# A change to a kernel

A Trainium2 kernel in Tile. Each change is traced through the code before it is run; then its result is given, and at the end why.

## The inputs

From the reference program:

~~~python
D_MODEL = 1024
BATCH = 1
SEQ = 256
DEPTH = 2
GRID_W = 64
MEM_LEN = 256
HEAD_DIM = 64
DA_HEADS = 4
DA_VDIM = 2 * HEAD_DIM
DA_QK = DA_HEADS * 2 * HEAD_DIM
DA_V = DA_HEADS * DA_VDIM
Q_BLOCK = 128
NA_HEADS = 8
NA_W = NA_HEADS * HEAD_DIM
NA_WIN_ROWS = 8
NA_WIN_COLS = 16
NA_QCOLS = 16
NA_KCOLS = 32
SC_W = 512
SC_K = 3
N_BRANCH = 3
BRANCH_W = 512
IN_SPLITS = (DA_QK, DA_QK, DA_V, NA_W, NA_W, NA_W, SC_W, SC_W, SC_W, N_BRANCH * D_MODEL)
IN_COLS = 7680
XA_HEADS = 4
XA_DIM = D_MODEL // XA_HEADS
D_FF = 2816
FFN_K = 3
ROPE_THETA = 10000.0
LN_EPS = 1e-5
DEPTH_2 = 1
N_MEM = 256
MAX_POS_OFFSET = 1024
BLOCK = 128
RMS_EPS = 1e-6
NEG_INF = -1e30
MLA_HEADS = 8
MLA_NOPE = 64
MLA_ROPE = 32
MLA_V = 64
MLA_QK_DIM = MLA_NOPE + MLA_ROPE
MLA_Q_RANK = 384
MLA_KV_RANK = 256
MLA_WIDTH = MLA_HEADS * MLA_V
DIL_PAIRS = ((128, 1), (512, 4), (2048, 16))
DIL_GROUPS = 3
DIL_HEADS_PER_GROUP = 4
DIL_HEADS = DIL_GROUPS * DIL_HEADS_PER_GROUP
DIL_HEAD_DIM = 128
MEM_HEADS = 4
def setup_inputs(seed=0):
    out = dict(first_inputs(seed))
    for name, value in second_inputs(seed + 1).items():
        if name != "x":
            out[name + "_2"] = value
    return out
def setup_inputs(seed=0):
    import zlib
    import numpy as np
    out = dict(_drawn_inputs(seed))
    spreads = {}
    factors = {'lam_q1': 4.107,
     'lam_q2': 3.223,
     'lam_k2': 4.772,
     'subln_g': 8.0,
     'rpb': 23.43,
     'ffn_conv_b': 8.0,
     'mla_q_norm_2': 9.408,
     'g_mem_2': 3.516,
     'conv_b_2': 6.963,
     'mla_kv_norm_2': 2.877}
    for name, (base, spread) in spreads.items():
        noise = np.random.default_rng([zlib.crc32(name.encode()), seed]).standard_normal(out[name].shape)
        drawn = base * np.exp(spread * noise) if base else spread * noise
        out[name] = __import__('jax').numpy.asarray(drawn.astype(out[name].dtype))
    for name, factor in factors.items():
        out[name] = (out[name] * factor).astype(out[name].dtype)
    return out
~~~

## The kernel

This version passes the check below. Parts that the changes do not touch are left out, as marked.

~~~python
import math
from contextlib import ExitStack
import numpy as np
import concourse.bacc as bacc
import concourse.bass as bass
import concourse.tile as tile
from concourse import mybir
from concourse.bass_utils import run_bass_kernel_spmd
from concourse.masks import make_identity
F32 = mybir.dt.float32
F32R = mybir.dt.float32r
I32 = mybir.dt.int32
# ... lines 13 to 16 left out
P = 128
D = 1024
S = 256
DEPTH = 2
KT = D // P
D_FF = 2816
FT = D_FF // P
# ... lines 24 to 52 left out
    def cols(name, src, sel, c0, nf, kt=None):
# ... lines 54 to 99 left out
        for h2 in range(2):
# ... lines 101 to 202 left out
RING = 6
# ... lines 204 to 210 stand in the diff
    def __getattr__(self, n):
# ... lines 212 to 214 left out
    def __getitem__(self, k):
# ... lines 216 to 222 stand in the diff
    def __init__(self, tc=None, a=None, out=None, order=None, ctx=None):
        self.dry = order is None
        self.order = [] if self.dry else order
# ... lines 226 to 232 stand in the diff
            self.cp = self.wp = self.xp = self.up = self.sp = self.ps = d
            return
        self.tc, self.nc, self.a, self.out = tc, tc.nc, a, out
        pool = lambda name, **k: ctx.enter_context(tc.tile_pool(name=name, bufs=1, **k))
# ... lines 237 to 239 left out
        self.up = pool("units")
# ... lines 241 to 245 left out
    def name(self, s):
        self.n += 1
        return f"{s}_{self.n}"
    def unit(self, dt=F32, name="u"):
# ... lines 250 to 256 stand in the diff
            return False
        n0 = self.n_load
        while self.n_load - n0 < most:
# ... lines 260 to 267 left out
    def split_weights(self, most=99):
# ... lines 269 to 272 left out
        while self.n_split - n0 < most:
# ... lines 274 to 278 left out
            src = self.ws[j // 2][:, (j % 2) * 1024:(j % 2) * 1024 + n]
# ... lines 280 to 286 stand in the diff
    def prefetch(self):
        while self.load_weights() or self.split_weights():
            pass
    def piece(self, key):
        i = self.i
        self.i += 1
        if self.dry:
# ... lines 294 to 302 stand in the diff
            self.freed[i] = True
            self.wt.pop(i)
    def spawn(self, gen, gap=GAP):
        th = Thread(gen, 0)
        self.pending.append((th, gap))
        return th
# ... lines 309 to 315 stand in the diff
            self.admit = self.t + gap
        for th in list(self.threads):
            if th.wake <= self.t:
                try:
                    th.wake = self.t + next(th.gen)
# ... lines 321 to 326 stand in the diff
        return [t.value for t in ths]
# ... lines 328 to 332 left out
    def split(self, src, hi, lo, scale=None):
# ... lines 334 to 348 stand in the diff
            w, i = self.piece(key)
            for f in range(nf):
                for k in range(kt):
                    c = (f * kt + k) * P
                    self.mm3(b[:, g * S:(g + 1) * S], [t[:, c:c + P] for t in w], x[k], k == 0, k == kt - 1)
                g += 1
            self.free(i)
            self.tick()
        return b
    def tok_piece(self, w, banks, x, k0, nk, nk_all, tt, nb):
        for k in range(nk):
            for b, bank in enumerate(banks):
                c = (k * len(banks) + b) * nb
# ... lines 362 to 367 stand in the diff
        for c, key in enumerate(keys):
            w, i = self.piece(key)
            if c < head:
                self.tok_piece(w, banks[0], x, c * nk, nk, nk_all, 0, nb)
                held.append((w, i))
                if c == head - 1:
                    if between is not None:
                        between()
                    for h, (w, i) in enumerate(held):
                        self.tok_piece(w, banks[1], x, h * nk, nk, nk_all, 1, nb)
                        self.free(i)
                        if h % 2:
                            self.tick()
                continue
            for tt in range(2):
                self.tok_piece(w, banks[tt], x, c * nk, nk, nk_all, tt, nb)
            self.free(i)
# ... lines 385 to 390 stand in the diff
        get = lambda k: x[k]() if callable(x[k]) else x[k]
# ... lines 392 to 397 stand in the diff
                self.free(i)
                self.tick()
            else:
                self.tok_piece(w, banks[0], xs, c, 1, n, 0, 512)
                held.append((c, xs, w, i))
# ... lines 403 to 414 stand in the diff
        return [[self.unit(F32R, "y"), self.unit(F32R, "y")] for _ in range(n // 2)]
    def new_xT(self):
        return [self.xp.tile([P, KT, S], F32R, tag=f"xT{j}", bufs=1, name=self.name("xT")) for j in range(2)]
    def ktiles(self, xT):
        return [[t[:, k, :] for t in xT] for k in range(KT)]
    def rstd(self, src, mul, eps, n=1):
# ... lines 421 to 430 left out
    def sumsq(self, src, acc, n, bias=0.0):
# ... lines 432 to 452 left out
    def to_T(self, x, tt, xT):
        for j in range(2):
            b = self.bank("tr")
            for k in range(4):
# ... lines 457 to 462 stand in the diff
            for k in range(4):
                self.nc.tensor.transpose(b[:, k * P:(k + 1) * P], x[:, (4 * j + k) * P:(4 * j + k + 1) * P], self.ident)
# ... lines 465 to 470 stand in the diff
                     True, True)
# ... lines 472 to 474 left out
    def exps(self, b, segs, bias=None):
# ... lines 476 to 478 left out
        if bias is None:
            nc.vector.tensor_reduce(m, b.rearrange("p (s n) -> p s n", s=2), AX.X, ALU.max, negate=True)
            src = b
# ... lines 482 to 494 left out
    def p_transpose(self, p):
        b = self.bank("pT")
        for qt in range(2):
# ... lines 498 to 508 stand in the diff
        (h0, l0), (h1, l1) = v
# ... lines 510 to 514 left out
# ... lines 515 to 528 stand in the diff
    def setup(self):
        nc, cp = self.nc, self.cp
        self.ident = cp.tile([P, P], F32, name="ident")
        if not self.dry:
# ... lines 533 to 539 left out
        self.pv = {n: self.pv_t[:, o:o + w] for n, (o, w) in PV_OFF.items()}
# ... lines 541 to 566 left out
    def positions(self):
# ... lines 568 to 572 left out
        for tt in range(2):
# ... lines 574 to 596 left out
        yield 1
        yield from self.q_table()
    def q_table(self):
# ... lines 600 to 605 stand in the diff
# ... lines 606 to 610 left out
            yield 1
            for tt in range(2):
# ... lines 613 to 618 stand in the diff
# ... lines 619 to 621 left out
        A, B = v3(ab[0]), v3(ab[1])
        parts = []
        for (u, v, op) in ((A, B, ALU.subtract), (B, A, ALU.add)):
            t1, t2 = self.unit(), self.unit()
            nc.vector.tensor_tensor(v3(t1), u, cos, ALU.mult)
# ... lines 627 to 636 stand in the diff
# ... lines 637 to 644 left out
# ... lines 645 to 650 stand in the diff
        nc.vector.tensor_scalar(d1, d1, self.nlam[:, l:l + 1], None, ALU.mult)
        self.normalise(e0, d0, FULL)
        for j, (c, n) in enumerate(FULL):
# ... lines 654 to 661 stand in the diff
# ... lines 662 to 667 left out
        on = self.unit()
# ... lines 669 to 679 stand in the diff
        bias = []
        for j in range(2):
            t = self.unit(F32, "bias")
            nc.sync.dma_start(t, self.a["nab"][l, 2 * hp + j].rearrange("p a k -> p (a k)"))
            bias.append(t)
# ... lines 685 to 690 stand in the diff
                self.mm3(o[:, j * S:(j + 1) * S], [t[:, hp * P:(hp + 1) * P] for t in vn[kt]],
                         [t[:, kt * S:(kt + 1) * S] for t in pT[j]], kt == 0, kt == 1)
# ... lines 693 to 698 stand in the diff
        while live:
            n = 1
            for j in list(live):
# ... lines 702 to 709 left out
    def mixer(self, l, xT, between):
        nc = self.nc
        key = lambda n, f: f"{n}{l}.{f}"
# ... lines 713 to 732 stand in the diff
                nc.vector.tensor_scalar(cv[:, s0:s0 + S], pr[:, s0:s0 + S], w3[:, 1, ft:ft + 1], None, ALU.mult)
                nc.vector.scalar_tensor_tensor(cv[:, s0 + 1:s0 + S], pr[:, s0:s0 + S - 1], w3[:, 0, ft:ft + 1],
                                               cv[:, s0 + 1:s0 + S], ALU.mult, ALU.add)
                nc.vector.scalar_tensor_tensor(cv[:, s0:s0 + S - 1], pr[:, s0 + 1:s0 + S], w3[:, 2, ft:ft + 1],
# ... lines 737 to 746 stand in the diff
                               lambda b, j: f"br{l}.{b}.{j}")
    def gate_merge(self, xT, ys, branch, ths, gkey, bkey, bias=None):
        nc = self.nc
        merged = []
        for j2 in range(2):
            m = [None, None]
            ts_ = {}
            for i in range(3):
                for p in range(2):
# ... lines 756 to 758 left out
                    if bias is None:
                        nc.scalar.activation(t, g, AF.Tanh, scale=0.5)
                    else:
                        for f in range(2):
# ... lines 763 to 768 stand in the diff
            for i in range(3):
                for p in range(2):
# ... lines 771 to 776 stand in the diff
                        nc.vector.tensor_tensor(m[p], m[p], t, ALU.add)
            for p in range(2):
                merged.append(self.split_unit(m[p], 0.5))
        return self.utiles(merged)
    def load_memT(self, first=False):
# ... lines 782 to 793 left out
# ... lines 794 to 799 stand in the diff
# ... lines 800 to 802 left out
                self.tick()
# ... lines 804 to 815 stand in the diff
            self.free(i)
            self.tick()
            if c < 7:
# ... lines 819 to 824 stand in the diff
            for qt in range(2):
                for f in range(2):
                    self.mm3(b[:, qt * S:(qt + 1) * S], [t[:, f * S + qt * P:f * S + (qt + 1) * P] for t in q],
# ... lines 828 to 844 stand in the diff
            h = k // 2
            if h not in oT:
                for hh in ((0, 1) if h == 0 else (2, 3)):
                    if hh not in oT:
# ... lines 849 to 899 stand in the diff
# ... lines 900 to 903 left out
    def mem2_T(self, mk):
        for tt in range(2):
# ... lines 906 to 911 left out
# ... lines 912 to 921 stand in the diff
# ... lines 922 to 924 left out
                self.tick()
# ... lines 926 to 937 stand in the diff
            self.free(i)
            self.tick()
# ... lines 940 to 952 stand in the diff
            nc.scalar.activation(c[:, :336], cb[tt][0][:, :336], AF.Copy)
            nc.scalar.activation(c[:, 336:672], cb[tt][1][:, :336], AF.Copy)
            ss = self.small(2)
            self.sumsq(c[:, :384], ss[:, 0:1], 384)
# ... lines 957 to 962 stand in the diff
            t, r = self.small(2), self.small(2)
            nc.vector.tensor_scalar(t[:, 0:1], ss[:, 0:1], 1.0 / 384, RMS_EPS, ALU.mult, ALU.add)
            nc.vector.tensor_scalar(t[:, 1:2], ss[:, 1:2], 1.0 / 256, RMS_EPS, ALU.mult, ALU.add)
            nc.gpsimd.tensor_tensor(r, t, self.mhalf[:, :2], ALU.pow)
            kr = c[:, 640:672]
# ... lines 968 to 975 left out
            nc.vector.tensor_tensor(kk[:, 0, 1], kk[:, 0, 1], tm[:, 16:], ALU.add)
            for j in range(1, 4):
                nc.vector.tensor_copy(kk[:, j], kk[:, 0])
# ... lines 979 to 985 stand in the diff
                nc.tensor.transpose(b[:, k * P:(k + 1) * P], c[:, k * P:(k + 1) * P], self.ident)
            for k in range(2):
                nc.tensor.transpose(b3[:, k * P:(k + 1) * P], c[:, 384 + k * P:384 + (k + 1) * P], self.ident)
            nc.tensor.transpose(krb[:, tt * P:(tt + 1) * P], c[:, 672:800], self.ident)
            o = slice(tt * P, (tt + 1) * P)
            for k in range(3):
# ... lines 992 to 998 stand in the diff
        ckT, krT = st["ckT"], st["krT"]
# ... lines 1000 to 1005 stand in the diff
                self.mm3(b[:, :S], [t[:, c:c + P] for t in w], ckT[k], k == 0, k == 1)
            kh, kl = self.unit(F32R), self.unit(F32R)
            for j in range(2):
# ... lines 1009 to 1011 left out
# ... lines 1012 to 1032 stand in the diff
            for k in range(3):
                c = (j * 3 + k) * P
                self.mm3(b[:, j * S:(j + 1) * S], [t[:, c:c + P] for t in w], st["cqT"][k], k == 0, k == 2)
        self.free(i)
# ... lines 1037 to 1042 stand in the diff
    def mla_pair(self, hp, q, st, y):
        gens = []
        for j in range(2):
            sl = slice(j * S, (j + 1) * S)
            gens.append(self.softmax_T(lambda b, sl=sl: self.scores_tri(b, [t[:, sl] for t in q],
# ... lines 1048 to 1053 stand in the diff
                        pT[j], True, True)
# ... lines 1055 to 1063 stand in the diff
            bias.append(t)
# ... lines 1065 to 1067 left out
            bs.append(b)
# ... lines 1069 to 1074 stand in the diff
        while not all(d.done for d in deps):
            yield 1
# ... lines 1077 to 1091 left out
            self.normalise(es[g], f3[:, 2 * g:2 * g + 2], TRI)
# ... lines 1093 to 1113 stand in the diff
        cb = self.c_product(xT, between)
# ... lines 1115 to 1132 stand in the diff
                    self.mla_kv(st)
                hp = {(0, 1): 0, (0, 2): 1, (1, 0): 2, (1, 1): 3}.get((h2, g))
                if hp is not None:
                    ths.append(self.spawn(self.mla_pair(hp, self.mla_q(hp, st), st, y_mla[hp])))
            ths += [self.spawn(self.dil_merge(2 * h2 + f, f, dst, dvs, y_dil[2 * h2 + f], deps)) for f in range(2)]
# ... lines 1138 to 1143 stand in the diff
            for b in range(3 * c, min(3 * c + 3, 16)):
# ... lines 1145 to 1148 left out
        for c in range(6):
            w, i = self.piece(f"c.{c}")
            if c < 4:
                go(c, w, 0)
                held.append((c, w, i))
                if c == 3:
                    between()
                    for (c_, w, i) in held:
                        go(c_, w, 1)
                        self.free(i)
                        if c_ % 2:
                            self.tick()
# ... lines 1161 to 1179 left out
    def run(self, upto=None):
# ... lines 1181 to 1184 left out
        for tt in range(2):
# ... lines 1186 to 1193 left out
        xT = self.new_xT()
        step(fill, 2)
        self.setup_rest()
        for tt in range(2):
# ... lines 1198 to 1258 left out
        self.out_product([f"wo.{k}" for k in range(8)], merged, self.rms_after(x, g, res))
        x, xT = res["x"], res["xT"]
        res["between"]()
# ... lines 1262 to 1268 stand in the diff
    def out_ln(self, keys, hT, x, rows, fill, n):
        res = {}
        self.out_product(keys, hT, self.ln_after(x, rows, res, fill, n))
        return res["x"], res["xT"], res["between"]
    def ln_after(self, x, rows, res, fill, n, last=False):
        res["x"] = [None, None]
        def tail(tt, xn):
            if last:
# ... lines 1277 to 1283 stand in the diff
                res["n0"] = self.rms_scale(y) if last else y
                return
            for _ in range(1):
                next(fill, None)
# ... lines 1288 to 1293 stand in the diff
                next(fill, None)
            res["between"] = lambda: tail(1, n1)
        return after
    def rms_after(self, x, g, res):
# ... lines 1298 to 1305 stand in the diff
                res["n0"] = n
                return
            res["xT"] = self.new_xT()
            tail(0, res["n0"])
            res["between"] = lambda: tail(1, n)
        return after
    def store(self, x):
        for tt in range(2):
# ... lines 1314 to 1335 left out
~~~

## The check

Each version is built for the chip and then run in the instruction-level simulator with its race detector on. The run must end, and the outputs must be finite and agree with the reference within bounds. A version can fail by a data race, a semaphore race, a deadlock, NaN or inf, wrong values, a read of memory that it has not written, or a refusal by the build. The simulator fills memory that was never written with NaN and refuses most reads of bytes that still belong to an earlier tile. Tile gives a tile its slot at its first write; tiles of one tag take their slots in the order in which the code first writes them, while other ready work may be reordered; a deadlock over slots is found when the kernel is built.

## Change 1, to the kernel above

~~~diff
--- before.py
+++ after.py
@@ -204,7 +204,7 @@
 STAGE = 2
 AHEAD = 5
 TAIL = 4
-UNITS = 42
+UNITS = 41
 NTHREADS = 4
 GAP = 2
 class Dry:
@@ -216,7 +216,7 @@
         return self
 class Thread:
     def __init__(self, gen, wake):
-        self.gen, self.wake, self.done, self.value = gen, wake, False, None
+        self.gen, self.wake, self.done, self.value, self.queued = gen, wake, False, None, True
 FULL = ((0, S), (S, S))
 TRI = ((0, P), (P, S))
 class Net:
@@ -226,7 +226,7 @@
         self.n = 0
         self.i = 0
         self.t = 0
-        self.threads, self.pending, self.admit = [], [], 0
+        self.threads, self.pending, self.admit, self.late, self.live = [], [], 0, [], 0
         if self.dry:
             d = Dry()
             self.tc = self.nc = self.a = self.out = d
@@ -250,7 +250,18 @@
         return self.up.tile([P, 512], dt, tag="u", bufs=UNITS, name=self.name(name))
     def small(self, n=2):
         return self.sp.tile([P, 8], F32, tag="s", bufs=40, name=self.name("s"))[:, :n]
+    def need(self, n):
+        while self.live + n > 7:
+            yield 1
+    def room(self, n):
+        while self.live + n > 8:
+            self.tick()
+    def drop(self, *banks):
+        def f():
+            self.live -= len(banks)
+        self.late.append(f)
     def bank(self, name="b"):
+        self.live += 1
         return self.ps.tile([P, 512], F32, tag="b", bufs=8, name=self.name(name))
     def load_weights(self, most=99):
         if self.dry:
@@ -280,7 +291,7 @@
             wh = self.wp.tile([P, 1024], F32R, tag="wh", bufs=RING, name=self.name("wh"))[:, :n]
             wl = self.wp.tile([P, 1024], F32R, tag="wl", bufs=RING, name=self.name("wl"))[:, :n]
             nc.scalar.activation(wh, src, AF.Copy)
-            nc.vector.tensor_tensor(wl, src, wh.bitcast(F32), ALU.subtract)
+            self.late.append(lambda wl=wl, src=src, wh=wh: nc.vector.tensor_tensor(wl, src, wh.bitcast(F32), ALU.subtract))
             self.wt[j] = (wh, wl)
             self.n_split += 1
         return self.n_split > n0
@@ -294,9 +305,9 @@
             self.order.append(key)
             return (self.nc, self.nc), i
         assert self.order[i] == key, (i, key, self.order[i])
-        self.i = i
-        self.prefetch()
-        self.i = i + 1
+        if i >= self.n_split:
+            self.prefetch()
+        self.flush()
         return self.wt[i], i
     def free(self, i):
         if not self.dry:
@@ -309,7 +320,7 @@
     def tick(self):
         self.t += 1
         self.prefetch()
-        if self.pending and len(self.threads) < NTHREADS and self.t >= self.admit:
+        if self.pending and sum(th.queued for th in self.threads) < NTHREADS and self.t >= self.admit:
             th, gap = self.pending.pop(0)
             th.wake = self.t
             self.threads.append(th)
@@ -321,6 +332,16 @@
                 except StopIteration as e:
                     th.done, th.value = True, e.value
                     self.threads.remove(th)
+        self.flush()
+    def flush(self):
+        for f in self.late:
+            f()
+        self.late = []
+    def start(self, gen):
+        th = Thread(gen, 0)
+        th.queued = False
+        self.threads.append(th)
+        return th
     def join(self, *ths):
         while not all(t.done for t in ths):
             self.tick()
@@ -334,15 +355,22 @@
         nc = self.nc
         if scale is None:
             nc.scalar.activation(hi, src, AF.Copy)
-            nc.vector.tensor_tensor(lo, src, hi.bitcast(F32), ALU.subtract)
+            self.late.append(lambda: nc.vector.tensor_tensor(lo, src, hi.bitcast(F32), ALU.subtract))
         else:
             nc.scalar.activation(hi, src, AF.Copy, scale=scale)
-            nc.vector.scalar_tensor_tensor(lo, src, scale, hi.bitcast(F32), ALU.mult, ALU.subtract)
+            self.late.append(lambda: nc.vector.scalar_tensor_tensor(lo, src, scale, hi.bitcast(F32), ALU.mult,
+                                                                    ALU.subtract))
+    def feat_unit(self, keys, x, scale=None):
+        b = self.feat(keys, x)
+        r = self.split_unit(b, scale)
+        self.drop(b)
+        return r
     def split_unit(self, src, scale=None, n=512):
         hi, lo = self.unit(F32R, "hi"), self.unit(F32R, "lo")
         self.split(src, hi[:, :n], lo[:, :n], scale)
         return hi, lo
     def feat(self, keys, x, kt=KT, nf=1):
+        self.room(1)
         b = self.bank("f")
         g = 0
         for key in keys:
@@ -362,6 +390,7 @@
                 self.mm3(bank[:, :nb], [t[:, tt * P:(tt + 1) * P] for t in x[k0 + k]], [t[:, c:c + nb] for t in w],
                          k0 + k == 0, k0 + k == nk_all - 1)
     def token(self, keys, x, nk, nblk, nb=512, head=0, between=None):
+        self.room(2 * nblk)
         banks = [[self.bank("t") for _ in range(nblk)] for _ in range(2)]
         nk_all = nk * len(keys)
         held = []
@@ -385,6 +414,7 @@
             self.tick()
         return banks
     def out_product(self, keys, x, after):
+        self.room(4)
         banks = [[self.bank("o") for _ in range(2)] for _ in range(2)]
         n = len(keys)
         held = []
@@ -392,6 +422,7 @@
         for c, key in enumerate(keys):
             w, i = self.piece(key)
             xs = {c: get(c)}
+            self.flush()
             if c < n - TAIL:
                 for tt in range(2):
                     self.tok_piece(w, banks[tt], xs, c, 1, n, tt, 512)
@@ -403,12 +434,13 @@
                 if len(held) == 2:
                     self.tick()
         after(0, banks[0])
+        self.drop(*banks[0])
         for j, (c, xs, w, i) in enumerate(held):
             self.tok_piece(w, banks[1], xs, c, 1, n, 1, 512)
             self.free(i)
             if j % 2:
                 self.tick()
-        after(1, banks[1])
+        after(1, banks[1], lambda: self.drop(*banks[1]))
     def utiles(self, units):
         return [[t[:, f * S:(f + 1) * S] for t in u] for u in units for f in range(2)]
     def new_y(self, n=4):
@@ -457,6 +489,7 @@
                 self.nc.tensor.transpose(b[:, k * P:(k + 1) * P], x[:, (4 * j + k) * P:(4 * j + k + 1) * P], self.ident)
             sl = [t[:, 4 * j:4 * j + 4, tt * P:(tt + 1) * P] for t in xT]
             self.split(b.rearrange("p (k t) -> p k t", k=4), sl[0], sl[1])
+            self.drop(b)
     def to_T_gain(self, x, tt, xk, gain):
         for j in range(2):
             b = self.bank("tr")
@@ -465,6 +498,7 @@
             for k in range(4):
                 hi, lo = [t[:, tt * P:(tt + 1) * P] for t in xk[4 * j + k]]
                 self.split(b[:, k * P:(k + 1) * P], hi, lo, gain[:, 4 * j + k:4 * j + k + 1])
+            self.drop(b)
     def scores(self, out, q, k, rows=slice(0, P)):
         for qt in range(2):
             self.mm3(out[:, qt * S:(qt + 1) * S], [t[rows, qt * P:(qt + 1) * P] for t in q], [t[rows, :] for t in k],
@@ -498,11 +532,13 @@
             for kt in range(2):
                 self.nc.tensor.transpose(b[:, kt * S + qt * P:kt * S + (qt + 1) * P],
                                          p[:, qt * S + kt * P:qt * S + (kt + 1) * P], self.ident)
+        self.drop(b)
         return self.split_unit(b)
     def p_transpose_tri(self, p):
         b = self.bank("pT")
         for dst, src in ((0, 0), (P, P), (S, S)):
             self.nc.tensor.transpose(b[:, dst:dst + P], p[:, src:src + P], self.ident)
+        self.drop(b)
         return self.split_unit(b[:, :384], n=384)
     def pv_tri(self, o, v, pT, first, last):
         mm = self.nc.tensor.matmul
@@ -515,14 +551,17 @@
         mm(o, lhsT=h0, rhs=pl[:, :S], start=False, stop=False)
         mm(o, lhsT=l0, rhs=ph[:, :S], start=False, stop=last)
     def softmax_T(self, score, segs, bias=None):
+        yield from self.need(1)
         b = self.bank("s")
         score(b)
         yield 1
         e, m, den = self.exps(b, segs, bias)
+        self.drop(b)
         yield 1
         self.nc.vector.reciprocal(den, den)
         self.normalise(e, den, segs)
         yield 1
+        yield from self.need(1)
         pT = self.p_transpose(e) if segs is FULL else self.p_transpose_tri(e)
         yield 1
         return pT
@@ -600,6 +639,7 @@
         nc, cp = self.nc, self.cp
         self.qtab = []
         for odd in range(2):
+            yield from self.need(1)
             b = self.bank("qt")
             tok = self.unit(F32, "tok").rearrange("p (s n) -> p s n", s=4)
             for tt in range(2):
@@ -613,6 +653,7 @@
                 nc.tensor.transpose(b[:, tt * P:(tt + 1) * P], tok[:, tt], self.ident)
             t = cp.tile([P, S], F32, name=f"qtab{odd}")
             nc.scalar.activation(t, b[:, :S], AF.Copy)
+            self.drop(b)
             self.qtab.append(t)
     def rope_parts(self, ab, scale):
         nc = self.nc
@@ -627,10 +668,12 @@
             nc.vector.tensor_tensor(v3(t2), v, sin, ALU.mult)
             nc.vector.tensor_tensor(t1, t1, t2, op)
             parts.append(self.split_unit(t1, scale))
+        self.drop(*ab)
         return parts
     def diff_head(self, l, h, qa, ka, va, y):
         nc = self.nc
         bs = []
+        yield from self.need(2)
         for m in range(2):
             b = self.bank("s")
             c = (h % 2) * 2 + m
@@ -645,6 +688,7 @@
             bs.append(b)
         yield 1
         (e0, _, d0), (e1, _, d1) = [self.exps(b, FULL) for b in bs]
+        self.drop(*bs)
         yield 1
         nc.vector.reciprocal(d0, d0)
         nc.vector.reciprocal(d1, d1)
@@ -654,8 +698,10 @@
             nc.vector.scalar_tensor_tensor(e0[:, c:c + n], e1[:, c:c + n], d1[:, j:j + 1], e0[:, c:c + n],
                                            ALU.mult, ALU.add)
         yield 1
+        yield from self.need(1)
         pT = self.p_transpose(e0)
         yield 1
+        yield from self.need(1)
         o = self.bank("o")
         for qt in range(2):
             for kt in range(2):
@@ -669,11 +715,14 @@
         yield 1
         for qt in range(2):
             nc.vector.tensor_scalar(on[:, qt * P:(qt + 1) * P], o[:, qt * P:(qt + 1) * P], r[:, qt:qt + 1], None, ALU.mult)
-        yield 1
+        self.drop(o)
+        yield 1
+        yield from self.need(1)
         b = self.bank("oT")
         for qt in range(2):
             nc.tensor.transpose(b[:, qt * P:(qt + 1) * P], on[:, qt * P:(qt + 1) * P], self.ident)
         self.split(b[:, :S], *y, self.sub[:, l:l + 1])
+        self.drop(b)
     def na_pair(self, l, hp, q, k, vn, y):
         nc = self.nc
         f = slice((hp % 2) * S, (hp % 2 + 1) * S)
@@ -685,6 +734,7 @@
         gens = [self.softmax_T(lambda b, j=j: self.scores(b, [t[:, f] for t in q], [t[:, f] for t in k],
                                                           slice(64 * j, 64 * j + 64)), FULL, bias[j]) for j in range(2)]
         pT = yield from self.both(gens)
+        yield from self.need(1)
         o = self.bank("o")
         for j in range(2):
             for kt in range(2):
@@ -693,6 +743,7 @@
         for j in range(2):
             rs = slice(64 * j, 64 * j + 64)
             self.split(o[rs, j * S:(j + 1) * S], y[0][rs], y[1][rs])
+        self.drop(o)
     def both(self, gens):
         res = [None] * len(gens)
         live = list(range(len(gens)))
@@ -713,20 +764,23 @@
         vb = self.token([key("v", k) for k in range(8)], xT, 1, 2, head=4, between=between)
         va = [self.split_unit(vb[tt][0]) for tt in range(2)]
         vn = [self.split_unit(vb[tt][1]) for tt in range(2)]
+        self.drop(*vb[0], *vb[1])
         two = lambda n, c: [key(n, 2 * c), key(n, 2 * c + 1)]
         ka = self.rope_parts([self.feat(two("ka", c), xT) for c in range(2)], None)
         qa = self.rope_parts([self.feat(two("qa", c), xT) for c in range(2)], 0.125)
         yau, ybu, ycu = self.new_y(), self.new_y(), self.new_y()
         ya, yb = self.utiles(yau), self.utiles(ybu)
         ths = [self.spawn(self.diff_head(l, h, qa, ka, va, ya[h])) for h in range(4)]
-        w3 = self.pv[f"scw{l}"].rearrange("p (k f) -> p k f", k=3) if not self.dry else self.nc
+        w3 = self.pvec(f"scw{l}", 3)
         def conv(c):
             gc = self.feat(two("gc", c), xT)
             gs = self.unit()
             nc.scalar.activation(gs, gc, AF.Copy)
+            self.drop(gc)
             hc = self.feat(two("hc", c), xT)
             pr, cv = self.unit(), self.unit()
             nc.vector.tensor_tensor(pr, hc, gs, ALU.mult)
+            self.drop(hc)
             for f in range(2):
                 ft = 2 * c + f
                 s0 = f * S
@@ -737,10 +791,11 @@
                                                cv[:, s0:s0 + S - 1], ALU.mult, ALU.add)
             gb = self.feat(two("gb", c), xT)
             nc.vector.tensor_tensor(cv, gb, cv, ALU.mult)
+            self.drop(gb)
             self.split(cv, *ycu[c])
         for c in range(2):
-            k = self.split_unit(self.feat(two("kb", c), xT))
-            q = self.split_unit(self.feat(two("qb", c), xT), 0.125)
+            k = self.feat_unit(two("kb", c), xT)
+            q = self.feat_unit(two("qb", c), xT, 0.125)
             ths += [self.spawn(self.na_pair(l, 2 * c + f, q, k, vn, yb[2 * c + f])) for f in range(2)]
             conv(c)
         return self.gate_merge(xT, [self.utiles(ycu), ya, yb], (2, 0, 1), ths, lambda b, f: f"g{l}.{b}.{f}",
@@ -763,6 +818,7 @@
                             col = branch[i] * 8 + 2 * j + f
                             nc.scalar.activation(t[:, f * S:(f + 1) * S], g[:, f * S:(f + 1) * S], AF.Tanh, scale=0.5,
                                                  bias=bias[:, col:col + 1])
+                    self.drop(g)
                     ts_[i, p] = t
             if j2 == 0:
                 self.join(*ths)
@@ -771,6 +827,7 @@
                     bk = self.feat([bkey(branch[i], 2 * j2 + p)], ys[i], kt=4, nf=2)
                     t = ts_[i, p]
                     nc.vector.scalar_tensor_tensor(t, t, 1.0, bk, ALU.add, ALU.mult)
+                    self.drop(bk)
                     if i == 0:
                         m[p] = t
                     else:
@@ -794,6 +851,7 @@
         return self.utiles(mh)
     def xa_k(self, l, mT, ks):
         for c in range(4):
+            self.room(1)
             b = self.bank("k")
             for f in range(2):
                 w, i = self.piece(f"xk{l}.{2 * c + f}")
@@ -804,12 +862,14 @@
                 if f == 0:
                     yield
             ks.append(self.split_unit(b))
+            self.drop(b)
             yield
     def xa_v(self, l, mT, vs):
         banks = None
         for c in range(8):
             w, i = self.piece(f"xv{l}.{c}")
             if banks is None:
+                self.room(4)
                 banks = [[self.bank("v") for _ in range(2)] for _ in range(2)]
             for tt in range(2):
                 self.tok_piece(w, banks[tt], mT, c, 1, 8, tt, 512)
@@ -819,6 +879,7 @@
                 yield
         for tt in range(2):
             vs.append([self.split_unit(banks[tt][h]) for h in range(2)])
+            self.drop(*banks[tt])
         yield
     def xa_head(self, h, q, ks):
         def score(b):
@@ -828,17 +889,19 @@
                              [t[:, f * S:(f + 1) * S] for t in ks[h]], f == 0, f == 1)
         return self.softmax_T(score, FULL)
     def xa_out(self, h, pT, vs):
+        self.room(1)
         o = self.bank("o")
         for f in range(2):
             for kt in range(2):
                 c0 = (h % 2) * 256 + f * P
                 self.mm3(o[:, f * S:(f + 1) * S], [t[:, c0:c0 + P] for t in vs[kt][h // 2]],
                          [t[:, kt * S:(kt + 1) * S] for t in pT], kt == 0, kt == 1)
+        self.drop(o)
         return self.split_unit(o)
     def cross(self, l, xT, ks, vs, after):
         ths = []
         for h in range(4):
-            q = self.split_unit(self.feat([f"xq{l}.{2 * h + f}" for f in range(2)], xT), 1.0 / 16)
+            q = self.feat_unit([f"xq{l}.{2 * h + f}" for f in range(2)], xT, 1.0 / 16)
             ths.append(self.spawn(self.xa_head(h, q, ks)))
         oT = {}
         def get(k):
@@ -849,51 +912,61 @@
                         oT[hh] = self.utiles([self.xa_out(hh, self.join(ths[hh])[0], vs)])
             return oT[h][k % 2]
         self.out_product([f"xo{l}.{k}" for k in range(8)], [lambda k=k: get(k) for k in range(8)], after)
-    def conv_taps(self, out, src, w, taps, bias):
-        nc = self.nc
-        nc.scalar.activation(out, src, AF.Identity, scale=w[0], bias=bias)
-        for sh, wj in zip(taps[1:], w[1:]):
+    def fa(self, name="fa"):
+        return self.up.tile([P, S], F32, tag="fa", bufs=8, name=self.name(name))
+    def conv_taps(self, out, src, w, taps):
+        for sh, wj in zip(taps, w):
             if sh < 0:
                 o, i = out[:, -sh:], src[:, :S + sh]
             else:
                 o, i = out[:, :S - sh], src[:, sh:]
-            nc.vector.scalar_tensor_tensor(o, i, wj, o, ALU.mult, ALU.add)
-    def silu_mul(self, a, u):
-        nc = self.nc
-        t = self.up.tile([P, S], F32, tag="ft", bufs=3, name=self.name("ft"))
-        nc.scalar.activation(t, a, AF.Tanh, scale=0.5)
-        nc.vector.scalar_tensor_tensor(t, t, 1.0, a, ALU.add, ALU.mult)
-        nc.vector.scalar_tensor_tensor(t, t, 0.5, u, ALU.mult, ALU.mult)
-        h = self.unit(F32R, "h")
+            self.nc.vector.scalar_tensor_tensor(o, i, wj, o, ALU.mult, ALU.add)
+    def ffn_tile(self, b, convs, taps, h):
+        nc = self.nc
+        zs = []
+        for c, w, bias in convs:
+            z = self.fa()
+            nc.scalar.activation(z, b[:, c:c + S], AF.Identity, scale=w[0], bias=bias)
+            zs.append(z)
+        yield 1
+        for z, (c, w, bias) in zip(zs, convs):
+            self.conv_taps(z, b[:, c:c + S], w[1:], taps[1:])
+        yield 1
+        t = self.fa("ft")
+        nc.scalar.activation(t, zs[0], AF.Tanh, scale=0.5)
+        yield 1
+        nc.vector.scalar_tensor_tensor(t, t, 1.0, zs[0], ALU.add, ALU.mult)
+        other = zs[1] if len(zs) > 1 else b[:, :S]
+        nc.vector.scalar_tensor_tensor(t, t, 0.5, other, ALU.mult, ALU.mult)
+        self.drop(b)
+        yield 1
         self.split(t, h[:, :S], h[:, S:])
-        return h
-    def fa(self):
-        return self.up.tile([P, S], F32, tag="fa", bufs=4, name=self.name("fa"))
+    def ffn(self, xT, after, up, down, convs, taps):
+        hs, ths = [], []
+        for f in range(FT):
+            b = self.feat([up(f, "u"), up(f, "g")], xT)
+            h = self.unit(F32R, "h")
+            ths.append(self.start(self.ffn_tile(b, convs(f), taps, h)))
+            hs.append(h)
+        def get(k):
+            if k >= FT - 6:
+                self.join(ths[k])
+                self.flush()
+            return hs[k][:, :S], hs[k][:, S:]
+        self.out_product([down(k) for k in range(FT)], [lambda k=k: get(k) for k in range(FT)], after)
+    def pvec(self, name, n):
+        if self.dry:
+            return self.nc
+        return self.pv[name].rearrange("p (k f) -> p k f", k=n)
     def ffn1(self, l, xT, after):
-        cw = self.pv[f"fcw{l}"].rearrange("p (k f) -> p k f", k=3) if not self.dry else self.nc
-        cb = self.pv[f"fcb{l}"] if not self.dry else self.nc
-        hs = []
-        for f in range(FT):
-            b = self.feat([f"fi{l}.{f}.u", f"fi{l}.{f}.g"], xT)
-            a = self.fa()
-            self.conv_taps(a, b[:, S:], [cw[:, j, f:f + 1] for j in (1, 0, 2)], (0, -1, 1), cb[:, f:f + 1])
-            hs.append(self.silu_mul(a, b[:, :S]))
-        self.out_product([f"fo{l}.{k}" for k in range(FT)], [[h[:, :S], h[:, S:]] for h in hs], after)
+        cw, cb = self.pvec(f"fcw{l}", 3), self.pvec(f"fcb{l}", 1)
+        self.ffn(xT, after, lambda f, s: f"fi{l}.{f}.{s}", lambda k: f"fo{l}.{k}",
+                 lambda f: [(S, [cw[:, j, f:f + 1] for j in (1, 0, 2)], cb[:, 0, f:f + 1])], (0, -1, 1))
     def ffn2(self, xT, after):
-        cw = self.pv["cw"].rearrange("p (k f) -> p k f", k=3) if not self.dry else self.nc
-        cb = self.pv["cb"] if not self.dry else self.nc
-        hs = []
-        for f in range(FT):
-            b = self.feat([f"fu.{f}.u", f"fu.{f}.g"], xT)
-            z = []
-            for s in range(2):
-                a = self.fa()
-                ff = s * FT + f
-                self.conv_taps(a, b[:, s * S:(s + 1) * S], [cw[:, j, ff:ff + 1] for j in (2, 1, 0)], (0, -1, -2),
-                               cb[:, ff:ff + 1])
-                z.append(a)
-            hs.append(self.silu_mul(z[0], z[1]))
-        self.out_product([f"fd.{k}" for k in range(FT)], [[h[:, :S], h[:, S:]] for h in hs], after)
+        cw, cb = self.pvec("cw", 3), self.pvec("cb", 1)
+        self.ffn(xT, after, lambda f, s: f"fu.{f}.{s}", lambda k: f"fd.{k}",
+                 lambda f: [(s * S, [cw[:, j, s * FT + f:s * FT + f + 1] for j in (2, 1, 0)],
+                             cb[:, 0, s * FT + f:s * FT + f + 1]) for s in range(2)], (0, -1, -2))
     def rms_scale(self, x):
         ss = self.small(1)
         self.sumsq(x, ss, D)
@@ -912,10 +985,12 @@
             yield 1
             self.nc.vector.tensor_scalar(m, m, r, None, ALU.mult)
             yield 1
+            yield from self.need(2)
             self.to_T_gain(m, tt, mk, self.pv["gmem"])
             yield 1
     def mem2_k(self, mT, ks):
         for c in range(2):
+            self.room(1)
             b = self.bank("k")
             for f in range(2):
                 w, i = self.piece(f"mk.{2 * c + f}")
@@ -926,12 +1001,14 @@
                 if f == 0:
                     yield
             ks.append(self.split_unit(b))
+            self.drop(b)
             yield
     def mem2_v(self, mT, vs):
         banks = None
         for c in range(4):
             w, i = self.piece(f"mv.{c}")
             if banks is None:
+                self.room(2)
                 banks = [[self.bank("v")] for _ in range(2)]
             for tt in range(2):
                 self.tok_piece(w, banks[tt], mT, 2 * c, 2, 8, tt, 512)
@@ -940,13 +1017,13 @@
             if c < 3:
                 yield
         vs += [self.split_unit(banks[tt][0]) for tt in range(2)]
+        self.drop(banks[0][0], banks[1][0])
         yield
     def mla_prep(self, cb, st):
         nc = self.nc
         cq = [[self.unit(F32R), self.unit(F32R)] for _ in range(2)]
         ck = [self.unit(F32R), self.unit(F32R)]
         cqT, ckT = self.utiles(cq)[:3], self.utiles([ck])
-        krb = self.bank("kr")
         cs_, rs_ = [], []
         for tt in range(2):
             c = self.xtile("c")
@@ -957,6 +1034,7 @@
             self.sumsq(c[:, 384:640], ss[:, 1:2], 256)
             cs_.append(c)
             rs_.append(ss)
+            self.drop(*cb[tt])
         yield 1
         for tt in range(2):
             c, ss = cs_[tt], rs_[tt]
@@ -979,7 +1057,10 @@
             nc.vector.tensor_scalar(c[:, :384], c[:, :384], r[:, 0:1], None, ALU.mult)
             nc.vector.tensor_scalar(c[:, 384:640], c[:, 384:640], r[:, 1:2], None, ALU.mult)
             yield 1
+        yield from self.need(3)
+        krb = self.bank("kr")
         for tt in range(2):
+            yield from self.need(2)
             c = cs_[tt]
             b, b3 = self.bank("cq"), self.bank("ck")
             for k in range(3):
@@ -992,7 +1073,9 @@
                 self.split(b[:, k * P:(k + 1) * P], cqT[k][0][:, o], cqT[k][1][:, o], self.pv["qn"][:, k:k + 1])
             for k in range(2):
                 self.split(b3[:, k * P:(k + 1) * P], ckT[k][0][:, o], ckT[k][1][:, o], self.pv["kvn"][:, k:k + 1])
+            self.drop(b, b3)
             yield 1
+        self.drop(krb)
         st.update(cqT=cqT, ckT=ckT, krT=self.split_unit(krb[:, :S], n=S))
     def mla_kv(self, st):
         nc = self.nc
@@ -1000,6 +1083,7 @@
         w, i = self.piece("uk")
         ks = []
         for f in range(4):
+            self.room(1)
             b = self.bank("k")
             for k in range(2):
                 c = (f * 2 + k) * P
@@ -1012,21 +1096,25 @@
                 self.split(b[rs, :S], kh[rs, cs], kl[rs, cs])
                 nc.scalar.activation(kh[ro, cs], krT[0][ro, :S].bitcast(F32), AF.Copy)
                 nc.vector.tensor_copy(kl[ro, cs], krT[1][ro, :S].bitcast(F32))
+            self.drop(b)
             ks.append((kh, kl))
         self.free(i)
         self.tick()
         w, i = self.piece("uv")
         vs = []
         for tt in range(2):
+            self.room(1)
             b = self.bank("v")
             for k in range(2):
                 self.mm3(b, [t[:, tt * P:(tt + 1) * P] for t in ckT[k]], [t[:, k * 512:(k + 1) * 512] for t in w],
                          k == 0, k == 1)
             vs.append(self.split_unit(b))
+            self.drop(b)
         self.free(i)
         self.tick()
         st.update(ks=ks, vs=vs)
     def mla_q(self, hp, st):
+        self.room(1)
         w, i = self.piece(f"uq.{hp}")
         b = self.bank("q")
         for j in range(2):
@@ -1037,6 +1125,7 @@
         q = self.unit()
         for j in range(2):
             self.nc.vector.tensor_tensor(q[:, j * S:(j + 1) * S], b[:, j * S:(j + 1) * S], self.qtab[j], ALU.mult)
+        self.drop(b)
         r = self.split_unit(q)
         self.tick()
         return r
@@ -1048,6 +1137,7 @@
                                                                         [t[:, sl] for t in st["ks"][hp]]),
                                        TRI, self.causal))
         pT = yield from self.both(gens)
+        yield from self.need(1)
         o = self.bank("o")
         for j in range(2):
             self.pv_tri(o[:, j * S:(j + 1) * S], [[t[:, hp * P:(hp + 1) * P] for t in st["vs"][kt]] for kt in range(2)],
@@ -1055,9 +1145,11 @@
         for j in range(2):
             rs = slice(64 * j, 64 * j + 64)
             self.split(o[rs, j * S:(j + 1) * S], y[0][rs], y[1][rs])
+        self.drop(o)
     def dil_group(self, g, h2, q, k, st):
         nc = self.nc
         bs, bias = [], []
+        yield from self.need(2)
         for f in range(2):
             t = self.unit(F32, "bias")
             nc.sync.dma_start(t[:, :384], self.a["c_dil"][g * 4 + 2 * h2 + f])
@@ -1069,6 +1161,7 @@
         yield 1
         for f in range(2):
             st[g, f] = self.exps(bs[f], TRI, bias[f])
+            self.drop(bs[f])
             yield 1
     def dil_merge(self, h, f, st, vs, y, deps):
         nc = self.nc
@@ -1093,21 +1186,26 @@
         yield 1
         pT = []
         for g in range(3):
+            yield from self.need(1)
             pT.append(self.p_transpose_tri(es[g]))
             yield 1
+        yield from self.need(1)
         o = self.bank("o")
         for g in range(3):
             self.pv_tri(o[:, :S], [[t[:, kt * S + f * P:kt * S + (f + 1) * P] for t in vs[g]] for kt in range(2)],
                         pT[g], g == 0, g == 2)
         self.split(o[:, :S], *y)
+        self.drop(o)
     def mem_head(self, h, q, ks, vs, y):
         sl = slice((h % 2) * S, (h % 2 + 1) * S)
         pT = yield from self.softmax_T(lambda b: self.scores(b, [t[:, sl] for t in q], [t[:, sl] for t in ks[h // 2]]), FULL)
+        yield from self.need(1)
         o = self.bank("o")
         for kt in range(2):
             self.mm3(o[:, :S], [t[:, h * P:(h + 1) * P] for t in vs[kt]], [t[:, kt * S:(kt + 1) * S] for t in pT],
                      kt == 0, kt == 1)
         self.split(o[:, :S], *y)
+        self.drop(o)
     def mixer2(self, xT, ks, vs, between):
         y_mla, y_dil, y_mem = [self.utiles(self.new_y()) for _ in range(3)]
         ths = []
@@ -1115,18 +1213,19 @@
         st = {}
         prep = self.spawn(self.mla_prep(cb, st))
         for c in range(2):
-            q = self.split_unit(self.feat([f"mq.{2 * c + f}" for f in range(2)], xT), 128 ** -0.5)
+            q = self.feat_unit([f"mq.{2 * c + f}" for f in range(2)], xT, 128 ** -0.5)
             ths += [self.spawn(self.mem_head(2 * c + f, q, ks, vs, y_mem[2 * c + f])) for f in range(2)]
         for h2 in range(2):
             dst, dvs, deps = {}, [], []
             for g in range(3):
-                k = self.split_unit(self.feat([f"dk.{g}.{2 * h2 + f}" for f in range(2)], xT))
-                q = self.split_unit(self.feat([f"dq.{g}.{2 * h2 + f}" for f in range(2)], xT), 128 ** -0.5)
+                k = self.feat_unit([f"dk.{g}.{2 * h2 + f}" for f in range(2)], xT)
+                q = self.feat_unit([f"dq.{g}.{2 * h2 + f}" for f in range(2)], xT, 128 ** -0.5)
                 deps.append(self.spawn(self.dil_group(g, h2, q, k, dst)))
                 vb = self.token([f"dv.{g}.{h2}.{c}" for c in range(2)], xT, 4, 1, nb=256)
                 hi, lo = self.unit(F32R), self.unit(F32R)
                 for tt in range(2):
                     self.split(vb[tt][0][:, :S], hi[:, tt * S:(tt + 1) * S], lo[:, tt * S:(tt + 1) * S])
+                    self.drop(vb[tt][0])
                 dvs.append((hi, lo))
                 if h2 == 0 and g == 0:
                     self.join(prep)
@@ -1138,6 +1237,7 @@
         return self.gate_merge(xT, [y_mem, y_mla, y_dil], (2, 0, 1), ths, lambda b, f: f"g2.{b}.{f}",
                                lambda b, j: f"br2.{b}.{j}", self.bgh)
     def c_product(self, xT, between):
+        self.room(4)
         banks = [[self.bank("c") for _ in range(2)] for _ in range(2)]
         held = []
         def go(c, w, tt):
@@ -1262,7 +1362,7 @@
         if upto == "mix2":
             return self.store(x)
         g = self.row(15)
-        def final(tt, bank):
+        def final(tt, bank, drop=None):
             y = self.rms_residual(x[tt], bank, g)
             nc.sync.dma_start(self.out[tt], y)
         self.ffn2(self.ktiles(xT), final)
@@ -1277,7 +1377,7 @@
                 self.to_T_gain(xn, tt, self.ktiles(res["xT"]), self.pv["gpre"])
             else:
                 self.to_T(xn, tt, res["xT"])
-        def after(tt, bank):
+        def after(tt, bank, drop=None):
             if tt == 0:
                 y = self.ln_a(x[0], bank, *rows)
                 res["x"][0] = y
@@ -1288,6 +1388,7 @@
             res["xT"] = self.new_xT()
             tail(0, res["n0"])
             y = self.ln_a(x[1], bank, *rows)
+            drop()
             res["x"][1] = y
             n1 = self.rms_scale(y) if last else y
             for _ in range(n - 1):
@@ -1298,8 +1399,10 @@
         res["x"] = [None, None]
         def tail(tt, xn):
             self.to_T_gain(xn, tt, self.ktiles(res["xT"]), self.pv["gffn"])
-        def after(tt, bank):
+        def after(tt, bank, drop=None):
             y = self.rms_residual(x[tt], bank, g)
+            if drop:
+                drop()
             res["x"][tt] = y
             n = self.rms_scale(y)
             if tt == 0:
~~~

### Trace

1. Hunks in order.
- `UNITS` 42→41: tag "u" loses one slot.
- `Thread.queued`, `self.late`, `self.live`: Python bookkeeping.
- `need`, `room`, `drop`, `bank`: a counter of live PSUM banks (tag "b", bufs=8); `drop` decrements it at the next flush.
- `split_weights`: the `wl` subtract (tag "wl") is deferred into `late`.
- `piece`: prefetch only if `i >= n_split`; then flush.
- `tick`: only queued threads count against NTHREADS; flush at the end; `flush` and `start` added.
- `split`: the `lo` write is deferred. `feat_unit` added.
- `feat`, `token`, `out_product`, `c_product`, `xa_*`, `mem2_*`, `mla_kv`, `mla_q`: `room` before banks, `drop` after; `out_product` flushes after `get(c)` and passes a drop callback.
- Thread bodies (`softmax_T`, `diff_head`, `na_pair`, `mla_pair`, `dil_*`, `mem_head`, `q_table`, `mem2_T`, `mla_prep`): `need` and `drop`; `krb` moves later.
- FFN: rewritten as `ffn_tile` threads; tag "fa" bufs 4→8; tag "ft" (3 slots) removed; `pvec` added.
- `final`, `after`: a `drop` argument.

2. Deferred `lo` writes: does any reader get traced before the flush? Tile orders by trace, so such a reader would read unwritten bytes.
- Weights: `piece` ends with `self.flush()` before `return self.wt[i], i`, so `wl` is traced before `mm3`. The lambda binds `wl=wl, src=src, wh=wh`.
- Main-line splits feeding `feat`/`token`: each matmul follows `self.piece(key)`, which flushes.
- Main-line splits feeding threads (q, k, qa, ka): `feat_unit` returns with `lo` pending, then `spawn`. `tick` admits a thread with `th.wake = self.t` and runs it before the closing flush, so a tick directly after the spawn would be the fault. Followed below.

3. What follows each spawn.
- `mixer`: after `spawn(self.diff_head...)` the loop calls `feat_unit(two("kb", c))` → `feat` → `self.room(1)`. `room` ticks only if `live + 1 > 8`; otherwise `piece` flushes first.
- `live` there: `self.drop(*vb[0], *vb[1])` was flushed by the next `piece`; ka's two banks were flushed during qa's feats; qa's two banks are still counted. No queued attention thread runs yet. `live` is about 2, so no tick happens and `piece` flushes the qa `lo` writes.
- `na_pair`: spawned after q's split, then `conv(c)` → `feat` → `room(1)`. Four `diff_head` threads may hold banks, and q's bank is still counted. If `live` is 8, `room` ticks before the flush. An `na_pair` admitted in that tick first runs `need(1)`: `8 + 1 > 7`, so it yields without reading q. The tick then flushes. The 7/8 gap closes this case.
- `cross`, `mem_head`: these begin in `softmax_T` with `need(1)`, so the same argument applies. After the last spawn in `cross`, `out_product` calls `room(4)`, which ticks when `live` ≥ 5. Is a tick possible with head 3 admitted and `live` 5 or 6? Heads 0–2 hold at most one bank each, and q's bank adds one: 4. No tick; `piece` flushes.
- `dil_group`: spawned, then `token(..., nblk=1)` → `room(2)`, which ticks at `live` ≥ 7. The thread's `need(2)` blocks at `live` ≥ 6. Closed.
- `mla_q`: `r = self.split_unit(q)` then `self.tick()`, which flushes before the spawn.
- `dvs` splits at g=2, then `dil_merge` is spawned; it reads `vs` only after several yields, each ending in a flush.

4. Within threads. `p_transpose` splits, then `yield 1`; the tick flushes before `pT` is read. In `both`, sub-generators step once per outer yield; lines 702–709 are left out. `softmax_T` ends `pT = ...; yield 1; return pT`, so a yield lies between split and return. `mla_prep` finishes with `split_unit(krb...)` inside a tick, and `join(prep)` returns after that tick's flush; `mla_kv` also starts with `piece("uk")`. In `mla_kv`, `kl[rs]` is deferred while `kl[ro]` is written at once: disjoint partitions, and `self.tick()` follows. `y` tiles reach `gate_merge` after `join` and `piece`.

5. `out_product`. `merged` splits are flushed by `piece`. `xa_out` returns a pending `lo` inside `get(c)`; the added `self.flush()` follows. `xa_out` reads `vs`, split in `xa_v` long before, with many flushes since. In `token`, `between()` runs `to_T` for tt=1 and leaves `lo` pending, then the held loop runs `tok_piece(w, banks[1], x, ..., 1, nb)`, which reads xT columns 128–255 of both hi and lo. The printed lines show:
`between()` / `for h, (w, i) in enumerate(held): self.tok_piece(w, banks[1], x, h * nk, nk, nk_all, 1, nb)`.
No `piece`, `tick` or `flush` lies between them.

6. Is `between` a `to_T` with deferred writes? `res["between"] = lambda: tail(1, n1)`; `tail` calls `self.to_T(xn, tt, res["xT"])` or `to_T_gain`. `to_T` does transposes, `self.split(...)`, `self.drop(b)`, for j = 0, 1, with no flush in the printed lines; the listing and the hunk together run contiguously from `bank("tr")` through `drop`. So `xT[1][:, k, 128:256]` is unwritten when traced. `mixer` calls `self.token(..., xT, 1, 2, head=4, between=between)`. At c=3, `between()` runs, then h=0: `tok_piece` reads `t[:, 128:256] for t in x[0]`, which includes the lo tile. `mm3` (left out) takes both parts as `pv_tri` does with `l0`. `free(i)` does not flush; the first tick comes after h=1. So k=0 and k=1 read lo columns 128–255 before their write is traced.

7. State of those bytes. The xT lo tile has its slot already: tail(0) wrote columns 0–127, flushed by a `piece`. Tag `xT1` has bufs=1, so columns 128–255 hold the previous xT tile's data for layer 1's mixer, or were never written for the first mixer if its `between` is the same kind of call (the setup lines in `run` are left out). `c_product` repeats the pattern: `between()` then `go(c_, w, 1)` with no flush. For layer 1 and `mixer2`, `between` comes from `ln_after`, whose `tail` is printed. The read of bytes still belonging to an earlier tile is what the simulator refuses. Tile would place the later write after the read, so no race arises.

8. Other callers of `res["between"]()` followed by `feat` are safe, since `piece` flushes.

9. FFN. Thread f starts after feat f and advances one step per tick; each feat gives two ticks and the thread needs five steps. So about three threads live, ffn2 using three "fa" tiles each; `t` is written at step 3 and z tiles die at step 4, keeping the count near 8 or under. `get(k)` joins only k ≥ 16; threads up to 15 finished long before. ACT and DVE reads of one bank are serialized by Tile. Taps: `w[1:]`, `taps[1:]` match the old order. SBUF grows by 1 KiB on "fa"/"ft" and shrinks by 2 KiB on "u".

10. Build risks. `UNITS = 41` with later `lo` first writes, and bank counts with `live` misbalanced, could give a slot deadlock or an endless `room` loop; `c_product`'s banks stay counted until `mla_prep` drops them, and `need(3)` then `need(2)` fit within 7. The peak unit count cannot be formed from the printed lines.

11. Weighing. A build deadlock is possible but not shown. The unflushed lo read after `between()` in `token` and `c_product` follows from printed lines on every schedule, so the forecast is a refused read of unwritten or stale xT bytes.

Verdict before the run: it reads memory that it has not written, or goes out of bounds (chance of passing: 8 in 100).

### Result

The version read memory that it had not written, or went out of bounds.

~~~text
RuntimeError: Attempt to read data for sbuf tensor xT_1029_6522 (id: 896) accessed memory that's potentially conflicting with
  - xT_730_4358 (line 449, 
~~~

## Trying a fix

Steps 5 to 7 found this. The message's `xT_1029` is the tile read, likely layer 1's; `xT_730` is the earlier tile whose bytes remain. The cut message names no instruction. A flush is owed directly after `between()` in `token`; `c_product` has the same slip.

~~~diff
--- before.py
+++ after.py
@@ -403,4 +403,5 @@
                     if between is not None:
                         between()
+                        self.flush()
                     for h, (w, i) in enumerate(held):
                         self.tok_piece(w, banks[1], x, h * nk, nk, nk_all, 1, nb)
@@ -1254,4 +1255,5 @@
                 if c == 3:
                     between()
+                    self.flush()
                     for (c_, w, i) in held:
                         go(c_, w, 1)
~~~

Both flushes trace the low halves of columns 128 to 255 before the second token tile's matmuls read them. No tile is added and no first write changes its place within its tag; the build had already passed. `live` falls slightly earlier; the admission test in `tick` does not read it. The main risk is another deferred write, in a left-out caller, that this refusal hid. Chance of passing: 83 in 100.

The patched version passed the check.

The run confirms that the two flushes suffice; it was a simulator pass, and the patched version was not run on a chip. The patch cures the fault: it moves the pending `lo` writes ahead of their readers and leaves every other deferral in place. The hunks ran together, so neither is proven alone. The `c_product` hunk rests on the printed code rather than on a message. Layer 1 as the failing place remains a likely reading.

## Why change 1 failed

The deciding rule comes from the code and the checker: Tile takes dependencies from trace order, and with `bufs=1` on the xT tags the bytes stay the previous xT tile's until the new write is traced. In the original kernel, `split` traced the subtract at once, which protected these lines. A chip would be harmed too (not run): the matmuls for the first two held pieces would take the earlier tile's low parts for tokens 128 to 255, since the fresh write is ordered after them.

The trace in hindsight. Steps 5 to 7 decided it. The message settles step 7's doubt: the bytes were an earlier tile's. That the run reached the simulator settles step 10: the build found no slot deadlock. The pass of the patched version, which keeps the 41 units and the `live` counts, agrees.

Step 6 inferred the left-out `mm3`, and step 7 the calls in `run` that hand `res["between"]` to `mixer` and `mixer2`, which are left out too; the fix rests on both. Steps 3 and 4 rested partly on left-out lines.

Step 2 is false where it says of main-line splits feeding `feat`/`token` that "each matmul follows `self.piece(key)`, which flushes": in `token`'s held loop no `piece` stands between the splits in `between()` and the first two pieces' matmuls, as step 5 itself finds. Step 2 also names `feat_unit` for qa and ka; these are split in `rope_parts`, which leaves its `lo` writes pending in the same way.

To carry over. When a change defers a write into a queue that is flushed later, check every path from the deferring call to the next reader for a flush. Callbacks such as `between()`, followed by matmuls on already fetched weights, bypass the flush in `piece`.
